# A change to a kernel

A Trainium2 kernel in Tile for eight cores. Each change is traced through the code before it is run; then its result is given, and at the end why.

## The reference

~~~python
import math
import jax, jax.numpy as jnp
from jax import lax
import numpy as np
D_MODEL = 2048
BATCH = 1
SEQ = 512
DEPTH = 1
HEAD_DIM = 128
MIX_WIDTH = D_MODEL
A_HEADS = MIX_WIDTH // (2 * HEAD_DIM)
B_HEADS = MIX_WIDTH // (2 * HEAD_DIM)
A_WIDTH = A_HEADS * HEAD_DIM
B_WIDTH = B_HEADS * HEAD_DIM
DIFF_DIM = HEAD_DIM // 2
IN_WIDTH = 3 * A_WIDTH + 3 * B_WIDTH
DILATED_CONFIGS = ((128, 1), (512, 4), (2048, 16))
ROPE_THETA = 500000.0
ROPE_FRACTION = 4
D_FF = ((-(-8 * D_MODEL // 3) + 255) // 256) * 256
Q_BLOCK = 128
RMS_EPS = 1e-6
SUBLN_EPS = 1e-5
NEG_INF = -1e30
kernel_name = 'hybrid_dilated_diff_attn_encoder_block'
def rmsnorm(x, g, eps=RMS_EPS):
    xf = x.astype(jnp.float32)
    y = xf * lax.rsqrt(jnp.mean(xf * xf, axis=-1, keepdims=True) + eps)
    return (y * g.astype(jnp.float32)).astype(x.dtype)
def rope_tables(seq, rot_dim):
    inv_freq = ROPE_THETA ** (-jnp.arange(0, rot_dim, 2, dtype=jnp.float32) / rot_dim)
    ang = jnp.arange(seq, dtype=jnp.float32)[:, None] * inv_freq[None, :]
    return jnp.cos(ang), jnp.sin(ang)
def rope(x, cos, sin):
    r2 = cos.shape[-1]
    shape = (x.shape[1],) + (1,) * (x.ndim - 3) + (r2,)
    c, s = cos.reshape(shape), sin.reshape(shape)
    x1, x2 = x[..., :r2], x[..., r2:2 * r2]
    return jnp.concatenate([x1 * c - x2 * s, x2 * c + x1 * s, x[..., 2 * r2:]], axis=-1).astype(x.dtype)
def dilated_branch(q, k, v, dil, half):
    B, S, H, Dh = q.shape
    L = S // dil
    nb = -(-L // half)
    Lp = nb * half
    def by_residue(a):
        return a.reshape(B, L, dil, H, Dh).transpose(0, 2, 3, 1, 4)
    qs = jnp.pad(by_residue(q), ((0, 0), (0, 0), (0, 0), (0, Lp - L), (0, 0))).reshape(B, dil, H, nb, half, Dh)
    kpad = ((0, 0), (0, 0), (0, 0), (half, Lp - L + half), (0, 0))
    kp = jnp.pad(by_residue(k), kpad).reshape(B, dil, H, nb + 2, half, Dh)
    vp = jnp.pad(by_residue(v), kpad).reshape(B, dil, H, nb + 2, half, Dh)
    def band(a):
        return jnp.concatenate([a[:, :, :, :-2], a[:, :, :, 1:-1], a[:, :, :, 2:]], axis=4)
    kb, vb = band(kp), band(vp)
    s = jnp.einsum('brhnqe,brhnke->brhnqk', qs, kb, preferred_element_type=jnp.float32) * (Dh ** -0.5)
    blk = jnp.arange(nb)[:, None, None]
    qa = jnp.arange(half)[None, :, None]
    kj = jnp.arange(3 * half)[None, None, :]
    kpos = blk * half - half + kj
    dist = kj - half - qa
    mask = (jnp.abs(dist) <= half) & (kpos >= 0) & (kpos < L)
    s = jnp.where(mask, s, NEG_INF)
    m = jnp.max(s, axis=-1, keepdims=True)
    p = jnp.exp(s - m)
    den = jnp.sum(p, axis=-1)
    o = jnp.einsum('brhnqk,brhnke->brhnqe', p, vb.astype(jnp.float32)) / den[..., None]
    lse = m[..., 0] + jnp.log(den)
    o = o.reshape(B, dil, H, Lp, Dh)[:, :, :, :L].transpose(0, 3, 1, 2, 4).reshape(B, S, H, Dh)
    lse = lse.reshape(B, dil, H, Lp)[:, :, :, :L].transpose(0, 3, 1, 2).reshape(B, S, H)
    return o, lse
def dilated_attention(q, k, v):
    outs, lses = [], []
    for window, dil in DILATED_CONFIGS:
        o, lse = dilated_branch(q, k, v, dil, window // (2 * dil))
        outs.append(o)
        lses.append(lse)
    w = jax.nn.softmax(jnp.stack(lses, axis=0), axis=0)
    return jnp.einsum('gbsh,gbshe->bshe', w, jnp.stack(outs, axis=0))
def diff_attention(q, k, v, lam):
    B, S, H, _, d = q.shape
    nqb = S // Q_BLOCK
    qb = q.reshape(B, nqb, Q_BLOCK, H, 2, d).transpose(1, 0, 3, 4, 2, 5)
    kt = k.transpose(0, 2, 3, 1, 4)
    vt = v.transpose(0, 2, 1, 3)
    def one_block(qblk):
        s = jnp.einsum('bhcqe,bhcke->bhcqk', qblk, kt, preferred_element_type=jnp.float32) * (d ** -0.5)
        p = jax.nn.softmax(s, axis=-1)
        a = p[:, :, 0] - lam * p[:, :, 1]
        return jnp.einsum('bhqk,bhke->bhqe', a, vt.astype(jnp.float32))
    o = lax.map(one_block, qb)
    return o.transpose(1, 0, 3, 2, 4).reshape(B, S, H, 2 * d)
def setup_float32(seed: int = 0) -> dict:
    key = jax.random.key(0)
    ks = jax.random.split(key, 11)
    f32 = jnp.float32
    def dense(k, shape):
        return jax.random.normal(k, shape, f32) * (shape[-2] ** -0.5)
    def gain(k, shape):
        return 1.0 + 0.02 * jax.random.normal(k, shape, f32)
    return {
        'x': jax.random.normal(ks[0], (BATCH, SEQ, D_MODEL), f32),
        'norm_attn': gain(ks[1], (DEPTH, D_MODEL)),
        'w_in': dense(ks[2], (DEPTH, D_MODEL, IN_WIDTH)),
        'lambda_qk': 0.1 * jax.random.normal(ks[3], (DEPTH, 4, DIFF_DIM), f32),
        'subln': gain(ks[4], (DEPTH, 2 * DIFF_DIM)),
        'w_out': dense(ks[5], (DEPTH, MIX_WIDTH, D_MODEL)),
        'norm_ffn': gain(ks[6], (DEPTH, D_MODEL)),
        'w_gate': dense(ks[7], (DEPTH, D_MODEL, D_FF)),
        'w_up': dense(ks[8], (DEPTH, D_MODEL, D_FF)),
        'w_down': dense(ks[9], (DEPTH, D_FF, D_MODEL)),
        'norm_final': gain(ks[10], (D_MODEL,)),
    }
def reference_float32(x, norm_attn, w_in, lambda_qk, subln, w_out, norm_ffn, w_gate, w_up, w_down, norm_final):
    B, S, _ = x.shape
    cos_a, sin_a = rope_tables(S, HEAD_DIM // ROPE_FRACTION)
    cos_b, sin_b = rope_tables(S, DIFF_DIM // ROPE_FRACTION)
    splits = [A_WIDTH, 2 * A_WIDTH, 3 * A_WIDTH, 3 * A_WIDTH + B_WIDTH, 3 * A_WIDTH + 2 * B_WIDTH]
    for l in range(DEPTH):
        h = rmsnorm(x, norm_attn[l])
        proj = h @ w_in[l]
        qa, ka, va, qb, kb, vb = jnp.split(proj, splits, axis=-1)
        qa = rope(qa.reshape(B, S, A_HEADS, HEAD_DIM), cos_a, sin_a)
        ka = rope(ka.reshape(B, S, A_HEADS, HEAD_DIM), cos_a, sin_a)
        va = va.reshape(B, S, A_HEADS, HEAD_DIM)
        ya = dilated_attention(qa, ka, va).astype(x.dtype).reshape(B, S, A_WIDTH)
        lam_init = 0.8 - 0.6 * math.exp(-0.3 * l)
        lq = lambda_qk[l].astype(jnp.float32)
        lam = jnp.exp(jnp.sum(lq[0] * lq[1])) - jnp.exp(jnp.sum(lq[2] * lq[3])) + lam_init
        qb = rope(qb.reshape(B, S, B_HEADS, 2, DIFF_DIM), cos_b, sin_b)
        kb = rope(kb.reshape(B, S, B_HEADS, 2, DIFF_DIM), cos_b, sin_b)
        vb = vb.reshape(B, S, B_HEADS, 2 * DIFF_DIM)
        yb = diff_attention(qb, kb, vb, lam)
        yb = (rmsnorm(yb, subln[l], SUBLN_EPS) * (1.0 - lam_init)).astype(x.dtype).reshape(B, S, B_WIDTH)
        x = x + jnp.concatenate([ya, yb], axis=-1) @ w_out[l]
        h = rmsnorm(x, norm_ffn[l])
        x = x + (jax.nn.silu(h @ w_gate[l]) * (h @ w_up[l])) @ w_down[l]
    return rmsnorm(x, norm_final)
_drawn_inputs = setup_float32
def setup_float32(seed=0):
    import zlib
    import numpy as np
    out = dict(_drawn_inputs(seed))
    spreads = {}
    factors = {'norm_attn': 2.67,
     'lambda_qk': 8.0,
     'subln': 5.097,
     'norm_ffn': 4.218,
     'norm_final': 2.864}
    for name, (base, spread) in spreads.items():
        noise = np.random.default_rng([zlib.crc32(name.encode()), seed]).standard_normal(out[name].shape)
        drawn = base * np.exp(spread * noise) if base else spread * noise
        out[name] = __import__('jax').numpy.asarray(drawn.astype(out[name].dtype))
    for name, factor in factors.items():
        out[name] = (out[name] * factor).astype(out[name].dtype)
    return out
def setup_inputs():
    return {k: jnp.asarray(v).astype(jnp.bfloat16) for k, v in setup_float32(0).items()}
def reference(**inputs):
    out = reference_float32(**{k: v.astype(jnp.float32) for k, v in inputs.items()})
    return jax.tree.map(lambda v: v.astype(jnp.bfloat16), out)
~~~

## The kernel

This version passes the check below. Parts that the changes do not touch are left out, as marked.

~~~python
import numpy as np
import ml_dtypes
import concourse.bass as bass
from concourse import mybir
from concourse.kernels.custom_comms.mesh import tile_mesh_einops_device
from contextlib import ExitStack
BF = mybir.dt.bfloat16
F32 = mybir.dt.float32
F16 = mybir.dt.float16
U16 = mybir.dt.uint16
ALU = mybir.AluOpType
ACT = mybir.ActivationFunctionType
AX = mybir.AxisListType
ENG = mybir.EngineType
G8 = [list(range(8))]
CORES = ("core_a", "core_b", "hbm")
S, D, HD, FF = 512, 2048, 128, 704
NT = S // 128
NK = D // 128
TOE = 2 * S - 128
XS = 16.0
def input_shard_spec():
    return {
        "w_out": (None, None, CORES),
        "norm_ffn": (None, CORES),
        "w_gate": (None, None, CORES),
        "w_up": (None, None, CORES),
        "w_down": (None, None, CORES),
        "norm_final": (CORES,),
    }
# ... lines 31 to 60 left out
PLAN = """
# ... lines 62 to 78 left out
    def __init__(self, eng, fn, deps, take, free):
        self.opts = eng if isinstance(eng, dict) else {eng: None}
        self.fn, self.deps, self.take, self.free = fn, deps, take, free
        self.done = None
class Order:
    def __init__(self, slots):
        self.ops = []
        self.slots = slots
        self.at = {n: i for r in slots.values() for i, n in enumerate(r) if n}
        self.freed_by = {}
    def add(self, eng, cost, fn, deps=(), prio=0.0, take=(), free=(), use=()):
        self.ops.append(Op(eng, fn, deps, take, free))
        return self.ops[-1]
# ... lines 92 to 113 left out
def kernel(tc, ins, outs):
# ... lines 115 to 120 left out
    logc_d = nc.inline_tensor(logc_np, name="logc_tab")
    pid = nc.sync.partition_id()
    x = ins["x"][0]
    w_in = ins["w_in"][0]
    def after(ins_, dep):
        tc.add_manual_dep(
            ins_.ins,
            dep.ins.name,
            mybir.DependencyInfo(mybir.DependencyClass.Sync, mybir.DependencyReason.DATA),
            reason="pace",
        )
    class Exchange:
        def __init__(self, dsts):
            self.cm = tc.collective(replica_groups=G8, shared_outs=dsts, sems=len(dsts))
            self.cc = self.cm.__enter__()
            self.sems, self.left = list(self.cc.sems), len(dsts)
        def send(self, pairs):
            incs = [
                self.cc.remote_dma_broadcast_einops(
                    dst, src, remote_sem=self.sems[i], repeat="R " + p + " -> S " + p.replace(" ", " R ", 1)
                )
                for i, (dst, src, p) in enumerate(pairs)
            ]
            for inc, (dst, _, _) in zip(incs, pairs):
                self.cc.wait_inc(self.sems.pop(0), inc, acquire=[dst])
            self.left -= len(pairs)
            if not self.left:
                self.cm.__exit__(None, None, None)
    with ExitStack() as es:
        pool = es.enter_context(tc.sbuf_pool(name="pers", bufs=1))
        ps = es.enter_context(tc.psum_pool(name="ps", bufs=1))
        banks = {"g": [ps.tile([128, 512], F32, name=f"g{i}") for i in range(6)]}
        banks["pt"] = [ps.tile([128, 512], F32, name="pt")]
        banks["oy"] = [ps.tile([128, 512], F32, name="oy")]
        NSLOT = {"g": 6, "pt": 2, "oy": 4}
        turn = dict.fromkeys(NSLOT, 0)
        def slot(tag, i, shape, dt):
            n = int(np.prod(shape[1:]))
            if tag == "g":
                bank, at = banks[tag][i], 0
            else:
                bank, at = banks[tag][0], i * (2048 // mybir.dt.size(dt) // NSLOT[tag])
            full = bank[:] if dt == F32 else bank[:].bitcast(dt)
            t = full[0 : shape[0], at : at + n]
            return t.rearrange("p (a b) -> p a b", a=shape[1]) if len(shape) == 3 else t
        def pst(shape, dt, tag):
            i = turn[tag]
            turn[tag] = (i + 1) % NSLOT[tag]
            return slot(tag, i, shape, dt)
        att_es, early_es = ExitStack(), ExitStack()
        qp = att_es.enter_context(tc.sbuf_pool(name="att", bufs=1, side="right"))
        ep = early_es.enter_context(tc.sbuf_pool(name="early", bufs=1))
        es.enter_context(tc.manual_schedule(engines={ENG.PE, ENG.SP, ENG.Activation, ENG.DVE}))
        ident = pool.tile([128, 128], BF, name="ident")
        xc = [ep.tile([128, NT, 256], BF, name="xc", tag="xc", bufs=4) for _ in range(8)]
        xsrc = x.rearrange("(t p) (c d) -> c p t d", p=128, c=8)
        wB = ep.tile([128, NK, 3, 128], BF, name="wB")
        wA = ep.tile([128, NK, 2, 128], BF, name="wA")
        wAv = ep.tile([128, NK, 128], BF, name="wAv")
        wv = w_in.rearrange("(k p) (i h e) -> k p i h e", p=128, i=6, h=8)
        def load_w(k, dst, i0, i1):
            nc.sync.dma_start(
                out=dst[:, k, :, :], in_=wv[k, :, i0:i1, bass.ds(pid, 1), :].rearrange("p i h e -> p (i h) e")
            )
        def load_v(k):
            nc.sync.dma_start(
                out=wAv[:, k : k + 4, :],
                in_=wv[k : k + 4, :, 2, bass.ds(pid, 1), :].rearrange("k p h e -> p k (h e)"),
            )
        nc.scalar.dma_start(out=ident[:], in_=ident_d[:, :])
        nc.sync.dma_start(out=xc[0][:], in_=xsrc[0])
        gn = pool.tile([18, 128], BF, name="gn")
        nc.scalar.dma_start(out=gn[0:16, :], in_=ins["norm_attn"][0].rearrange("(k p) -> k p", p=128))
        nc.scalar.dma_start(out=gn[16:18, :], in_=ins["norm_ffn"][0].rearrange("(k p) -> k p", p=128))
        xs = pool.tile([128, NT, 256], BF, name="xs")
        rope_t = ep.tile([128, 4, S], F16, name="rope_t")
        perm = pool.tile([128, 3, 128], F16, name="perm")
        lamt = pool.tile([128, 4, 64], BF, name="lamt")
        subg = pool.tile([128, 128], BF, name="subg")
        gfin = pool.tile([128, 256], BF, name="gfin")
        logc = qp.tile([128, TOE], F32, name="logc")
        wo_sb = qp.tile([128, 16, 256], BF, name="wo_sb")
        for c in range(8):
            load_w(2 * c, wB, 3, 6)
            load_w(2 * c + 1, wB, 3, 6)
            if c < 7:
                nc.sync.dma_start(out=xc[c + 1][:], in_=xsrc[c + 1])
        for i, width in ((0, 128), (2, 64)):
            nc.gpsimd.memset(rope_t[:, i, :], float(width) ** -0.25)
            nc.gpsimd.memset(rope_t[:, i + 1, :], 0.0)
        for c in range(2):
            nc.sync.dma_start(out=rope_t[64 * c : 64 * c + 16, 2:4, :], in_=rope_d[16 * c : 16 * c + 16, 2:4, :])
        for k in range(0, NK, 4):
            for i in (1, 0):
                nc.sync.dma_start(
                    out=wA[:, k : k + 4, i, :],
                    in_=wv[k : k + 4, :, i, bass.ds(pid, 1), :].rearrange("k p h e -> p k (h e)"),
                )
            if k == 0:
                nc.sync.dma_start(out=perm[:], in_=perm_d[:, :, :])
                nc.sync.dma_start(out=rope_t[0:32, 0:2, :], in_=rope_d[:, 0:2, :])
            if k == 8:
                nc.sync.dma_start(out=lamt[:], in_=ins["lambda_qk"][0].partition_broadcast(128))
                nc.sync.dma_start(out=subg[:], in_=ins["subln"][0].partition_broadcast(128))
        for k in range(0, NK, 4):
            load_v(k)
        nc.sync.dma_start(
            out=xs[:],
            in_=x.rearrange("(t p) (c d) -> p t c d", p=128, c=8)[:, :, bass.ds(pid, 1), :].rearrange(
                "p t c d -> p (t c) d"
            ),
        )
        nc.sync.dma_start(out=logc[:], in_=logc_d[:, :])
        nc.sync.dma_start(out=gfin[:], in_=ins["norm_final"][:].partition_broadcast(128))
        paced, depth = [], [4]
        def load(dst, src):
            d = nc.sync.dma_start(out=dst, in_=src)
            if len(paced) >= depth[0]:
                after(d, paced[-depth[0]])
            paced.append(d)
        wos = ins["w_out"][0].rearrange("(k p) c -> p k c", p=128)
        for k in (8, 12, 0, 4):
            load(wo_sb[:, k : k + 4, :], wos[:, k : k + 4, :])
        wgu_src = {n: ins[n][0].rearrange("(k p) c -> p k c", p=128) for n in ("w_gate", "w_up")}
        wgu = [pool.tile([128, NK, 2, w], BF, name=f"wgu{c}") for c, w in enumerate((256, 448))]
        def load_gu(c, ks=(0, 4, 8, 12)):
            for i, n in enumerate(("w_gate", "w_up")):
                for k in ks:
                    load(wgu[c][:, k : k + 4, i, :], wgu_src[n][:, k : k + 4, 256 * c : (256, 704)[c]])
        def gu_w(c, i, w, k):
            if c == 0:
                return wgu[0][:, k, w, 128 * i : 128 * i + 128]
            if c + i == 3:
                return F["wmix"][:, k, :, :].rearrange("p w f -> p (w f)")
            at = 256 * c - 256 + 128 * i
            return wgu[1][:, k, w, at : at + 128]
        load_gu(0, (0, 4))
        depth[0] = 3
        warm = pool.tile([128, 128], BF, name="warm")
        nc.vector.memset(warm[:], 0.0)
        epst = pool.tile([128, 2], F32, name="epst")
        nc.vector.memset(epst[:, 0:1], 1e-6)
        nc.vector.memset(epst[:, 1:2], 1e-6 / XS**2)
        ones16 = pool.tile([128, 128], F16, name="ones16")
        nc.vector.memset(ones16[:], 1.0)
        onesb = pool.tile([128, 128], BF, name="onesb")
        nc.vector.memset(onesb[:], 1.0)
        nc.scalar.preload_act_table_set("natural_log_exp_and_others")
        def rsqrt(ss, n, eps, name):
            t = pool.tile(list(ss.shape), F32, name=name + "_m", tag=name + "_m", bufs=4)
            nc.scalar.activation(t[:], ss, ACT.Ln, scale=1.0 / n, bias=eps)
            r = pool.tile(list(ss.shape), F32, name=name, tag=name, bufs=4)
            nc.scalar.activation(r[:], t[:], ACT.Exp, scale=-0.5)
            return r
        for i in range(26):
            nc.tensor.matmul(slot("oy", 3, [128, 128], F32), warm[:], warm[:], start=True, stop=True)
        gps = pst([128, 18], BF, "oy")
        nc.tensor.transpose(gps, gn[:], ident[0:18, 0:18])
        gaf = pool.tile([128, 18], F32, name="gaf")
        nc.vector.tensor_scalar(gaf[:, 0:16], gps[:, 0:16], 1.0 / XS, None, ALU.mult)
        nc.vector.tensor_copy(gaf[:, 16:18], gps[:, 16:18])
        hT = ep.tile([128, NK, S], F16, name="hT")
        def make_h(k):
            pt = slot("g", 4 + k % 2, [128, NT, 128], BF)
            for t in range(NT):
                nc.tensor.transpose(pt[:, t, :], xc[k // 2][:, t, (k % 2) * 128 : (k % 2) * 128 + 128], ident[:])
            src = pt.rearrange("p t c -> p (t c)")
            if k % 2 == 0:
                nc.vector.tensor_scalar(hT[:, k, :], src, gaf[:, k : k + 1], None, ALU.mult)
            else:
                nc.scalar.activation(hT[:, k, :], src, ACT.Copy, scale=gaf[:, k : k + 1])
        acc3 = [slot("g", 0, [128, S], F32), slot("g", 1, [128, 256], F32), slot("g", 2, [128, NT, 128], F32)]
        def mm_v(acc, h, k):
            for t in range(NT):
                nc.tensor.matmul(
                    acc[:, t, :],
                    hT[:, k, t * 128 : (t + 1) * 128],
                    wB[:, k, 2, :] if h else wAv[:, k, :],
                    start=k == 0 and t == 0,
                    stop=k == NK - 1 and t == NT - 1,
                    skip_group_check=True,
                )
        h2 = [[pool.tile([128, 8, 256], BF, name=f"h2_{i}{j}") for j in range(2)] for i in range(2)]
        sqj = [h2[1][i][:, 0, :] for i in range(2)]
        ssall = pool.tile([128, 8, NT], F32, name="ssall")
        idh = ep.tile([128, 128], F16, name="idh")
        nc.vector.tensor_copy(idh[:], ident[:])
        def sum_squares(c, t):
            part, acc = xc[c][:, t, :], ssall[:, c, t : t + 1]
            if t % 2 == 0:
                nc.scalar.activation(sqj[0], part, ACT.Square, accum_out=acc)
            else:
                nc.vector.tensor_tensor_reduce(sqj[1], part, part, 1.0, 0.0, ALU.mult, ALU.add, acc)
        ss1 = pool.tile([128, NT], F32, name="ss1")
        rbc1 = ep.tile([128, S], F16, name="rbc1")
        dg1 = ep.tile([128, NT, 128], F16, name="dg1")
        tabs = ep.tile([128, 4, S], F16, name="tabs")
        lsum = pool.tile([128, 2], F32, name="lsum")
        ljunk = pool.tile([128, 64], F32, name="ljunk")
        lexp = pool.tile([128, 2], F32, name="lexp")
        nlam = pool.tile([128, 1], F32, name="nlam")
        subgf = pool.tile([128, 128], F32, name="subgf")
        def mk_tab(i):
            nc.vector.tensor_tensor(tabs[:, i, :], rope_t[:, i, :], rbc1[:], ALU.mult)
        make_h(0)
        make_h(1)
        for k in range(NK):
            nc.tensor.matmul(acc3[0], wB[:, k, 1, :], hT[:, k, :], start=k == 0, stop=k == NK - 1)
            nc.tensor.matmul(acc3[1], wB[:, k, 0, :], hT[:, k, 0:256], start=k == 0, stop=k == NK - 1)
            mm_v(acc3[2], 1, k)
            if k + 2 < NK:
                make_h(k + 2)
            if k == 0:
                for t in range(NT):
                    sum_squares(0, t)
            if k + 2 < NK:
                for t in range(2 * (k % 2), 2 * (k % 2) + 2):
                    sum_squares(k // 2 + 1, t)
        v = {h: qp.tile([128, NT, 128], BF, name=f"v{h}") for h in (0, 1)}
        yT = {h: [qp.tile([128, 256], BF, name=f"yT{h}{i}") for i in range(2)] for h in (0, 1)}
        yall = {h: [qp.tile([128, 8, 256], BF, name=f"yall{h}{i}") for i in range(2)] for h in (0, 1)}
        xT = pool.tile([128, 2, S], BF, name="xT")
        xg2 = pool.tile([128, 2, S], F32, name="xg2")
        ssa = [pool.tile([128, 8, 2], F32, name=f"ssa{i}") for i in range(2)]
        hg = [pool.tile([128, 2, 256], BF, name=f"hg{i}") for i in range(2)]
        ex = {0: Exchange([yall[1][0][:], yall[0][0][:], h2[0][0][:], h2[0][1][:], ssa[0][:]])}
        T = {}
        def sb(name, shape, dt, bufs=1):
            pl = ep if name[:2] in ("ra", "u0", "u1") else qp
            T[name] = t = pl.tile(shape, dt, name=name.split("/")[0], tag=name.split("/")[0], bufs=bufs)
            return t
        od = Order({"g": ["acc0", "acc1", "acc2", None, None, None], "pt": [None] * 2, "oy": [None] * 4})
        for i in range(3):
            T[f"acc{i}"] = acc3[i]
        def ps_(name, shape, dt, tag):
            T[name] = slot(tag, od.at[name], shape, dt)
            return T[name]
        def add_rs1():
            R = {}
            def red():
                nc.vector.tensor_reduce(ss1[:], ssall[:].rearrange("p r t -> p t r"), AX.X, ALU.add)
            def rs():
                R["rs1"] = rsqrt(ss1[:], D * XS**2, epst[:, 1:2], "rs1")
            def dg():
                for t in range(NT):
                    nc.vector.tensor_scalar(dg1[:, t, :], idh[:], R["rs1"][:, t : t + 1], None, ALU.mult)
            def rb():
                p = ps_("rb", [128, S], F32, "g")
                nc.tensor.matmul(p, ones16[:], dg1[:].rearrange("p t j -> p (t j)"), start=True, stop=True)
            r = od.add("DVE", 0.12, red, [], prio=-20)
            r1 = od.add("ACT", 0.43, rs, [r], prio=-20)
            r = od.add("DVE", 0.65, dg, [r1], prio=-20)
            r = od.add("PE", 0.27, rb, [r], prio=-20, take=[("g", "rb")])
            both = {"ACT": 0.48, "DVE": 0.6}
            return R, r1, od.add(both, 0, lambda e, nm: cp(e, nm, rbc1[:], T["rb"]), [r], prio=-20, free=["rb"])
        def cp(e, nm, dst, src):
            return (e.copy if nm == "ACT" else e.tensor_copy)(dst, src)
        R, o_rs1, o_rbc1 = add_rs1()
        tab_ops = {}
        def add_tab(i, prio):
            tab_ops[i] = od.add("DVE", 0.33, lambda: mk_tab(i), [o_rbc1], prio=prio)
# ... lines 382 to 385 left out
        def lam1():
            for i in range(2):
                nc.vector.tensor_tensor_reduce(
                    ljunk[:], lamt[:, 2 * i, :], lamt[:, 2 * i + 1, :], 1.0, 0.0, ALU.mult, ALU.add, lsum[:, i : i + 1]
                )
            nc.vector.tensor_scalar(subgf[:], subg[:], 0.8, None, ALU.mult)
        l1 = od.add("DVE", 0.5, lam1, [od.add("NONE", 4.5, lambda: None)], prio=-5)
        l2 = od.add("ACT", 0.1, lambda: nc.scalar.activation(lexp[:], lsum[:], ACT.Exp), [l1], prio=5)
# ... lines 394 to 401 left out
        def add_rope(n, segs, acc, deps, prio):
            W = sum(w for _, _, w in segs)
# ... lines 404 to 407 left out
            def raw(e, nm):
                cp(e, nm, sb(raw_n, [128, S], F16)[:, 0:W], T[acc])
            def u():
                t = sb(u_n, [128, 2, S], F16)
                for (head, r0, w), o_ in zip(segs, at):
                    for i in range(2):
                        nc.vector.tensor_tensor(
                            t[:, i, o_ : o_ + w],
                            T[raw_n][:, o_ : o_ + w],
                            tabs[:, 2 * head + i, r0 : r0 + w],
                            ALU.mult,
                        )
            def rot():
                p = ps_(f"rot/{n}", [128, W], F32, "g")
                t = T[u_n]
                for (head, _, w), o_ in zip(segs, at):
                    nc.tensor.matmul(
                        p[:, o_ : o_ + w],
                        perm[:, head, :],
                        t[:, 1, o_ : o_ + w],
                        start=o_ == 0,
                        stop=o_ + w == W,
                        skip_group_check=True,
                    )
            def o():
                nc.vector.tensor_tensor(sb(n, [128, W], F16)[:], T[f"rot/{n}"], T[u_n][:, 0, 0:W], ALU.add)
            both = {"ACT": 0.06 + 0.42 * f, "DVE": 0.07 + 0.53 * f}
            ropes.append(n)
            r = od.add(both, 0, raw, deps + rope_ends[-2:-1], prio=prio, free=[acc])
            tabs_ = [tab_ops[2 * h + i] for h in {h for h, _, _ in segs} for i in range(2)]
            r = od.add("DVE", 0.13 * len(segs) + 0.54 * f, u, [r] + tabs_, prio=prio)
            r = od.add("PE", 0.27 * f, rot, [r], prio=prio, take=[("g", f"rot/{n}")])
            rope_ends.append(od.add("DVE", 0.07 + 0.53 * f, o, [r], prio=prio, free=[f"rot/{n}"]))
            return rope_ends[-1]
        okB = add_rope("kB", [(1, 0, S)], "acc0", [], -6)
        oqB = add_rope("qB", [(1, 0, 256)], "acc1", [], -5)
        def add_evac_v(h, acc, deps, prio):
            def f(e, nm):
                if nm == "DVE":
                    e.tensor_tensor(v[h][:], T[acc], R["rs1"][:].unsqueeze(2).to_broadcast([128, NT, 128]), ALU.mult)
                else:
                    for t in range(NT):
                        e.activation(v[h][:, t, :], T[acc][:, t, :], ACT.Copy, scale=R["rs1"][:, t : t + 1])
            return [od.add({"DVE": 0.62, "ACT": 1.0}, 0, f, deps + [o_rs1], prio=prio, free=[acc])]
        def mm_half(acc, w, k, h, first, last):
            nc.tensor.matmul(
                acc, w, hT[:, k, 256 * h : 256 * h + 256], start=first, stop=last, skip_group_check=True
            )
        def p_k(k):
            nc.tensor.matmul(T["aK"], wA[:, k, 1, :], hT[:, k, :], start=k == 0, stop=k == NK - 1)
        def p_q0(k):
            mm_half(T["aQ0"], wA[:, k, 0, :], k, 0, k == 0, k == NK - 1)
        def p_v(k):
            mm_v(T["aV"], 0, k)
        def p_q1(k):
            mm_half(T["aQ1"][:, 0:256], wA[:, k, 0, :], k, 1, k == 0, False)
            mm_half(T["aQ1"][:, 256:512], wB[:, k, 0, :], k, 1, False, k == NK - 1)
        proj = {}
        def add_proj(n, shape, f, k, cost, prio):
            def g():
                if k == 0:
                    ps_(n, shape, F32, "g")
                f(k)
            d = ([proj[n]] if n in proj else []) + ([landed[n, k]] if (n, k) in landed else [])
            proj[n] = od.add("PE", cost, g, d, prio=prio, take=[("g", n)] if k == 0 else [])
        landed = {}
        for k in range(NK):
            at = max(0, -0.2 + 1.46 * (k // 4)) + 0.45 * (k > 3) + 0.4 * (k > 11)
            if k % 4 == 0:
                landed["aK", k] = od.add("NONE", at, lambda: None)
                landed["aQ0", k] = od.add("NONE", at + 0.73, lambda: None)
            if k % 4 == 0:
                landed["aV", k] = od.add("NONE", 6.6 + 0.73 * (k // 4), lambda: None)
        for k in range(NK):
            add_proj("aK", [128, S], p_k, k, 0.265, 1000 + k)
            add_proj("aQ0", [128, 256], p_q0, k, 0.132, 1000 + k)
        for k in range(NK):
            add_proj("aV", [128, NT, 128], p_v, k, 0.265, 1500)
        for k in range(NK):
            add_proj("aQ1", [128, S], p_q1, k, 0.265, 1510)
        pv0 = proj["aV"]
        okA = add_rope("kA", [(0, 0, S)], "aK", [proj["aK"]], 2)
        oqA = add_rope("qA", [(0, 0, 256)], "aQ0", [proj["aQ0"]], 3)
        oq1 = add_rope("q1", [(0, 256, 256), (1, 256, 256)], "aQ1", [proj["aQ1"]], 49)
        ovB = add_evac_v(1, "acc2", [], 8)
        ovA = add_evac_v(0, "aV", [pv0], 9)
        def small(name):
            return sb(name, [128, 1], F32, 4)
        pv_ops = {}
        def add_T(n, src, deps, prio):
            mine_, before = f"pts{n[0]}{int(n[1]) % 2}/{n}", n[0] + str(int(n[1]) - 2)
            def tr():
                p = ps_(f"pT/{n}", [128, NT, 128], BF, "pt")
                for kb in range(NT):
                    nc.tensor.transpose(p[:, kb, :], T[src][:, kb * 128 : (kb + 1) * 128], ident[:])
            def ev(e, nm):
                cp(e, nm, sb(mine_, [128, NT, 128], BF)[:], T[f"pT/{n}"])
            r = od.add("PE", 0.27, tr, deps, prio=prio, take=[("pt", f"pT/{n}")])
            r = [r] + ([pv_ops[before]] if before in pv_ops else [])
            return od.add({"ACT": 0.48, "DVE": 0.33}, 0, ev, r, prio=prio, free=[f"pT/{n}"])
        def add_PV(n, h, deps, prio):
            def f():
                o = ps_(f"o/{n}", [128, 128], F32, "oy")
                for kb in range(NT):
                    nc.tensor.matmul(o, T[f"pts{n[0]}{int(n[1]) % 2}/{n}"][:, kb, :], v[h][:, kb, :], start=kb == 0, stop=kb == NT - 1)
            pv_ops[n] = od.add("PE", 0.27, f, deps, prio=prio, take=[("oy", f"o/{n}")])
            return pv_ops[n]
        def add_Y(n, h, t, deps, prio):
            def f():
                nc.tensor.transpose(ps_(f"yp/{n}", [128, 128], BF, "oy"), T[f"y/{n}"][:], ident[:])
            def g(e, nm):
                last = cp(e, nm, yT[h][t // 2][:, (t % 2) * 128 : (t % 2) * 128 + 128], T[f"yp/{n}"])
                if h == 0 and t == 1:
                    at = len(paced)
                    load_gu(0, (8, 12))
                    after(paced[at], last)
            r = od.add("PE", 0.07, f, deps, prio=prio, take=[("oy", f"yp/{n}")])
            return od.add({"ACT": 0.16, "DVE": 0.16}, 0, g, [r], prio=prio, free=[f"yp/{n}"])
        def add_AG(fn, cost, deps, prio):
            r = od.add("CC", 0.2, fn, deps, prio=prio)
            return od.add("DQ", cost, lambda: None, [r], prio=prio)
        def add_B(t, prio):
# ... lines 530 to 532 left out
            def sc():
                for c in range(2):
                    cs = slice(c * 64, c * 64 + 64)
                    p = ps_(f"s{c}/{n}", [128, S], F32, "g")
                    nc.tensor.matmul(p, T[qn][cs, qs], T["kB"][cs, :], start=True, stop=True)
            s0 = od.add("PE", 0.27, sc, [oqB if t < 2 else oq1, okB], prio=prio, take=[("g", f"s0/{n}"), ("g", f"s1/{n}")])
            ex = []
            for c in range(2):
                def mx(c=c):
                    nc.vector.tensor_reduce(small(f"nm{c}/{n}")[:], T[f"s{c}/{n}"], AX.X, ALU.max, negate=True)
                def e(c=c):
                    nc.scalar.activation(
                        sb(f"p{c}/{n}", [128, S], BF, 4)[:],
                        T[f"s{c}/{n}"],
                        ACT.Exp,
                        bias=T[f"nm{c}/{n}"][:],
                        accum_out=small(f"d{c}/{n}")[:],
                    )
                m = od.add("DVE", 0.6, mx, [s0], prio=prio)
                ex.append(od.add("ACT", 0.66, e, [m], prio=prio, free=[f"s{c}/{n}"]))
            def comb():
                d0, d1 = T[f"d0/{n}"], T[f"d1/{n}"]
                r1, cc = small(f"r1/{n}"), small(f"cc/{n}")
                nc.vector.reciprocal(r1[:], d1[:])
                nc.vector.tensor_scalar(cc[:], d0[:], r1[:], nlam[:], ALU.mult, ALU.mult)
                a = sb(f"a/{n}", [128, S], BF, 4)
                nc.vector.scalar_tensor_tensor(a[:], T[f"p1/{n}"][:], cc[:], T[f"p0/{n}"][:], ALU.mult, ALU.add)
                nc.vector.tensor_scalar(small(f"e/{n}")[:], d0[:], d0[:], 1e-5, ALU.mult, ALU.mult)
            r = od.add("DVE", 1.32, comb, ex + [l3], prio=prio)
            r = add_T(n, f"a/{n}", [r], prio)
            r = add_PV(n, 1, [r] + ovB, prio)
            def sq():
                jk = sb(f"jk/{n}", [128, 128], BF, 2)
                nc.scalar.activation(jk[:], T[f"o/{n}"], ACT.Square, accum_out=small(f"ss/{n}")[:])
                T[f"m/{n}"] = rsqrt(T[f"ss/{n}"][:], HD, T[f"e/{n}"][:], "mB")
            def y():
                nc.vector.scalar_tensor_tensor(
                    sb(f"y/{n}", [128, 128], BF, 8)[:], T[f"o/{n}"], T[f"m/{n}"][:], subgf[:], ALU.mult, ALU.mult
                )
            r = od.add("ACT", 0.71, sq, [r], prio=prio, use=[f"o/{n}"])
            r = od.add("DVE", 0.26, y, [r, l1], prio=prio, free=[f"o/{n}"])
            return add_Y(n, 1, t, [r], prio)
        def add_A(t, prio):
            n = f"A{t}"
            def sc():
                p = ps_(f"s/{n}", [128, S], F32, "g")
                nc.tensor.matmul(p, T["qA" if t < 2 else "q1"][:, (t % 2) * 128 : (t % 2) * 128 + 128], T["kA"][:], start=True, stop=True)
            def mx():
                at = S - 128 - 128 * t
# ... lines 582 to 590 left out
                )
                nc.vector.tensor_scalar(small(f"nm/{n}")[:], T[f"mx/{n}"][:], -1.0, None, ALU.mult)
            def e():
                nc.scalar.activation(
                    sb(f"p/{n}", [128, S], BF, 4)[:],
                    T[f"sm/{n}"][:],
                    ACT.Exp,
                    bias=T[f"nm/{n}"][:],
                    accum_out=small(f"d/{n}")[:],
                )
            r = od.add("PE", 0.27, sc, [oqA if t < 2 else oq1, okA], prio=prio, take=[("g", f"s/{n}")])
# ... lines 602 to 606 left out
            def y(e, nm):
                t = sb(f"y/{n}", [128, 128], BF, 8)
                if nm == "DVE":
                    e.tensor_scalar(t[:], T[f"o/{n}"], T[f"r/{n}"][:], None, ALU.mult)
                else:
                    e.activation(t[:], T[f"o/{n}"], ACT.Copy, scale=T[f"r/{n}"][:])
# ... lines 613 to 619 left out
        def add_ag(i, deps):
            for h in (1, 0):
                ag[h, i] = add_AG(
                    lambda h=h: ex[i].send([(yall[h][i][:], yT[h][i][:], "p s")]),
                    1.5 if i == 0 else 4.0,
                    [ys[h, 2 * i], ys[h, 2 * i + 1]] + deps,
                    10 * i - h,
                )
        def mm_wo(head, h, j, r0, r1):
            for r in range(r0, r1):
                nc.tensor.matmul(
                    T[f"wo{h}{j}"],
                    wo_sb[:, head * 8 + r, j * 128 : (j + 1) * 128],
                    yall[head][h][:, r, :],
                    start=head == 1 and r == 0,
                    stop=head == 0 and r == 7,
                )
        def add_xT(j):
            def tr():
                p = ps_(f"xTp{j}", [128, NT, 128], BF, "pt")
                for t in range(NT):
                    nc.tensor.transpose(p[:, t, :], xs[:, t, j * 128 : (j + 1) * 128], ident[:])
            def xcp(e, nm):
                cp(e, nm, xT[:, j, :], T[f"xTp{j}"].rearrange("p t c -> p (t c)"))
            def mul():
                nc.vector.tensor_scalar(xg2[:, j, :], xT[:, j, :], gaf[:, 16 + j : 17 + j], None, ALU.mult)
            r = od.add("NONE", 9.2, lambda: None)
            r = od.add("PE", 0.27, tr, [r], prio=-1, take=[("pt", f"xTp{j}")])
            r = od.add({"ACT": 0.48, "DVE": 0.33}, 0, xcp, [r], prio=-1, free=[f"xTp{j}"])
            return od.add("DVE", 0.4, mul, [r], prio=-1)
# ... lines 650 to 654 left out
                    def f(h=h, j=j, q=q):
                        if q == 0:
                            ps_(f"wo{h}{j}", [128, 256], F32, "g")
                        mm_wo(1, h, j, 2 * q, 2 * q + 2)
# ... lines 659 to 663 left out
        F = {}
        def close_early():
            early_es.close()
            F["p"] = fp = es.enter_context(tc.sbuf_pool(name="ffn1", bufs=1, reuse_waits="tile"))
            F["rbc2"] = fp.tile([128, S], F32, name="rbc2")
            F["x1T"] = fp.tile([128, 2, S], F32, name="x1T")
            F["x1s"] = fp.tile([128, 2, S], F16, name="x1s")
            F["id16"] = fp.tile([128, 128], F16, name="id16")
            F["wmix"] = fp.tile([128, NK, 2, 64], BF, name="wmix")
            F["actg0"] = [fp.tile([128, 8, w], BF, name=f"actg0{c}") for c, w in enumerate(AW)]
            nc.vector.tensor_scalar(F["id16"][:], ident[:], XS, None, ALU.mult)
        AW = (512, 512, 384)
        closed = od.add("DVE", 0.15, close_early, [pv0, oqA, oq1, okA, oqB, okB, tab_ops[0], tab_ops[1], tab_ops[2], tab_ops[3]], prio=30)
        def ft(name, shape, dt, bufs=2):
            F[name] = t = F["p"].tile(shape, dt, name=name.split("/")[0], tag=name.split("/")[0], bufs=bufs)
            return t
        h2ag, rb_ops, arrive = {}, [], {}
        def add_out(h, p):
# ... lines 682 to 684 left out
            for j in range(2):
                def hgf(j=j):
                    last = nc.vector.scalar_tensor_tensor(
                        hg[h][:, j, :], T[f"wo{h}{j}"], gaf[:, 16 + j : 17 + j], xg2[:, j, hs], ALU.mult, ALU.add
                    )
                    if h == 0 and j == 1:
                        at = len(paced)
                        load_gu(1)
                        after(paced[at], last)
                r = od.add("PE", 1.06, lambda j=j: mm_wo(0, h, j, 0, 8), [r, ag[0, h]], prio=p)
                hgs.append(od.add("DVE", 0.4, hgf, [r, oxT[j]], prio=p, use=[f"wo{h}{j}"]))
            for j in range(2):
                send = lambda j=j: ex[h].send([(h2[h][j][:], hg[h][:, j, :], "p s")])
                h2ag[h, j] = add_AG(send, (2.0 if j == 0 else 1.6) if h == 0 else 3.0, [hgs[j]], p + j)
            if h == 0:
                arrive[0] = od.add("NONE", 10.2, lambda: None, hgs)
                arrive[1] = od.add("NONE", 6.2, lambda: None, [arrive[0]])
            def x1f():
                for j in range(2):
                    nc.vector.tensor_tensor(F["x1T"][:, j, hs], T[f"wo{h}{j}"], xT[:, j, hs], ALU.add)
            def sqf():
                nc.scalar.activation(ft(f"sq2/{h}", [128, 2, 256], BF)[:], F["x1T"][:, :, hs], ACT.Square)
# ... lines 707 to 718 left out
            def sspf():
                nc.scalar.copy(ft(f"ssp/{h}", [128, 2], F32)[:], T[f"ss2p{h}"])
            def agf():
                ex[h].send([(ssa[h][:], F[f"ssp/{h}"][:], "p t")])
                if h == 0:
                    ex[1] = Exchange(
                        [yall[1][1][:], yall[0][1][:], h2[1][0][:], h2[1][1][:], ssa[1][:]]
                        + [F["actg0"][c][:] for c in range(3)]
                    )
            def redf():
                nc.vector.tensor_reduce(
                    ft(f"ss2/{h}", [128, 2], F32)[:], ssa[h][:].rearrange("p r t -> p t r"), AX.X, ALU.add
                )
            def rsf():
                F[f"rs2/{h}"] = rsqrt(F[f"ss2/{h}"][:], D, epst[:, 0:1], "rs2")
            def dgf():
                rs = F[f"rs2/{h}"]
                hi, lo = ft(f"hi2/{h}", [128, 2], BF), ft(f"lo2/{h}", [128, 2], F32)
                hif = ft(f"hif2/{h}", [128, 2], F32)
                nc.vector.tensor_copy(hi[:], rs[:])
                nc.vector.tensor_copy(hif[:], hi[:])
                nc.vector.tensor_tensor(lo[:], rs[:], hif[:], ALU.subtract)
                dg = ft(f"dg2/{h}", [128, 2, 2, 128], BF)
                for i, part in enumerate((hif, lo)):
                    for tt in range(2):
                        nc.vector.tensor_scalar(dg[:, i, tt, :], ident[:], part[:, tt : tt + 1], None, ALU.mult)
            def bcf():
                p = ps_(f"rb2{h}", [128, 256], F32, "pt")
                for i in range(2):
                    nc.tensor.matmul(
                        p, onesb[:], F[f"dg2/{h}"][:, i].rearrange("p t j -> p (t j)"), start=i == 0, stop=i == 1
                    )
            def rbf():
                nc.scalar.copy(F["rbc2"][:, hs], T[f"rb2{h}"])
# ... lines 753 to 766 left out
        def mm_gu(a, h, c, i, w, n0, n1):
            for n in range(n0, n1):
                j, r = n // 8, n % 8
                nc.tensor.matmul(
                    a, gu_w(c, i, w, 2 * r + j), h2[h][j][:, r, :], start=n == 0, stop=n == NK - 1
                )
# ... lines 773 to 776 left out
            def s1():
                nc.vector.tensor_tensor(ft(f"g1{key[2]}/" + key, [128, 256], F32, 1)[0:n], g, rb[0:n, :], ALU.mult)
            def s2():
                e = ft(f"sg{key[2]}/" + key, [128, 256], F32, 1)
                nc.scalar.activation(e[0:n], F[f"g1{key[2]}/" + key][0:n], ACT.Exp, scale=-1.0)
                nc.scalar.activation(e[0:n], e[0:n], ACT.Ln, bias=1.0)
                nc.scalar.activation(e[0:n], e[0:n], ACT.Exp, scale=-1.0)
            def s3():
                u1 = ft(f"u1{key[2]}/" + key, [128, 256], F32, 1)
                nc.vector.tensor_tensor(u1[0:n], u, rb[128 - n : 128, :], ALU.mult)
                nc.vector.tensor_tensor(u1[0:n], u1[0:n], F[f"g1{key[2]}/" + key][0:n], ALU.mult)
            def s4():
                sg, u1 = F[f"sg{key[2]}/" + key], F[f"u1{key[2]}/" + key]
                if n == 128:
                    nc.vector.tensor_tensor(mine[:, i * 256 : i * 256 + 256], sg[:], u1[:], ALU.mult)
                else:
                    for o in range(2):
                        os_ = slice(o * 128, o * 128 + 128)
                        nc.vector.tensor_tensor(
                            mine[o * 64 : o * 64 + 64, 256:384], sg[0:64, os_], u1[0:64, os_], ALU.mult
                        )
            return s1, s2, s3, s4
        def mine_tile(c):
            return F["p"].tile([128, AW[c]], BF, name="mine", tag=f"mine{c}", bufs=1 if c == 2 else 2)
        def mix(w):
            def f(e, nm):
                cp(e, nm, F["wmix"][:, :, w, :], wgu[1][:, :, w, 384:448])
            return od.add({"DVE": 0.6, "ACT": 0.95}, 0, f, [arrive[w], closed], prio=4000)
        mixes = [mix(w) for w in range(2)]
        last, done, acts = None, {}, []
# ... lines 807 to 813 left out
                def f(c=c, i=i, w=w, n0=n0, n1=n1, key=key):
                    if n0 == 0:
                        ps_("GU"[w] + key, [128, 256], F32, "g")
                    mm_gu(T["GU"[w] + key], 0, c, i, w, n0, n1)
# ... lines 818 to 826 left out
                def mk(step, c=c, i=i, key=key, mixed=mixed):
                    def f():
                        if step == 0:
                            if f"mine{c}" not in F:
                                F[f"mine{c}"] = mine_tile(c)
                            g, u = (T["G" + key][0:64], T["G" + key][64:128]) if mixed else (T["G" + key], T["U" + key])
                            F["act" + key] = act_ops(0, c, i, g, u, F[f"mine{c}"])
                        F["act" + key][step]()
                    return f
# ... lines 836 to 840 left out
            def agf(c=c):
                ex[1].send([(F["actg0"][c][:], F[f"mine{c}"][:], "p f")])
# ... lines 843 to 846 left out
        fp = F["p"]
        dp = es.enter_context(tc.sbuf_pool(name="ffn2", bufs=1, side="right", reuse_waits="tile"))
        wd = dp.tile([128, 8, 5, 256], BF, name="wd")
        wd6 = dp.tile([128, 8, 256], BF, name="wd6")
# ... lines 851 to 856 left out
        actg = [F["actg0"], [dp.tile([128, 8, w], BF, name=f"actg1{c}") for c, w in enumerate(AW)]]
# ... lines 858 to 875 left out
        fins = [dp.tile([128, 8, 258], U16, name=f"fin{i}")[:] for i in range(3)]
        fin_last = dp.tile([128, 8, 2, 130], U16, name="fin3")
# ... lines 878 to 880 left out
        def finish(t, po, c0, c1, parts):
            w = c1 - c0
            pay = dp.tile([128, 258], U16, name="pay", tag="pay", bufs=2)
            sq = dp.tile([128, 256], BF, name="sq3", tag="sq3", bufs=2)
# ... lines 885 to 894 left out
            elif c1 < 256:
                rest(NT - 2, held[0])
                bias = dp.tile([128, 1], F32, name="bias3")
# ... lines 898 to 904 left out
        def total(part):
            f, a, b = part
            ss3 = dp.tile([128, 1], F32, name="ss3", tag="ss3", bufs=4)
            nc.vector.tensor_reduce(
                ss3[:], f[:, :, b - a : b - a + 2].bitcast(F32).rearrange("p r o -> p (r o)"), AX.X, ALU.add
            )
            return ss3
        def rest(t, parts, bias=None):
            r3 = rsqrt(total(parts[-1])[:], D, epst[:, 0:1] if bias is None else bias, "r3")
            o = dp.tile([128, 8, 256], BF, name="o", tag="o", bufs=2)
            for i, (r0, r1) in enumerate(((0, 3), (3, 6), (6, 8)) if t == NT - 1 else ((0, 4), (4, 8))):
# ... lines 916 to 919 left out
                nc.vector.tensor_scalar(dst, src.bitcast(BF), r3[:], None, ALU.mult)
                def store(r0=r0, r1=r1, q=nc.scalar if t == NT - 1 and i == 1 else nc.sync):
                    return q.dma_start(
                        out=out[0, t * 128 : (t + 1) * 128, 256 * r0 : 256 * r1],
                        in_=o[:, r0:r1].rearrange("p r f -> p (r f)"),
                    )
# ... lines 926 to 975 left out
~~~

## The check

Each version is built for the chip and then run in the instruction-level simulator with its race detector on. The run must end, and the outputs must be finite and agree with the reference within bounds. A version can fail by a data race, a semaphore race, a deadlock, NaN or inf, wrong values, a read of memory that it has not written, or a refusal by the build. The simulator fills memory that was never written with NaN and refuses most reads of bytes that still belong to an earlier tile. Tile gives a tile its slot at its first write; tiles of one tag take their slots in the order in which the code first writes them, while other ready work may be reordered; a deadlock over slots is found when the kernel is built.

## Change 1, to the kernel above

~~~diff
--- before.py
+++ after.py
@@ -172,7 +172,12 @@
         ep = early_es.enter_context(tc.sbuf_pool(name="early", bufs=1))
         es.enter_context(tc.manual_schedule(engines={ENG.PE, ENG.SP, ENG.Activation, ENG.DVE}))
         ident = pool.tile([128, 128], BF, name="ident")
-        xc = [ep.tile([128, NT, 256], BF, name="xc", tag="xc", bufs=4) for _ in range(8)]
+        xc = [ep.tile([128, NT, 256], BF, name=f"xc{c}") for c in range(4)]
+        h2 = [[pool.tile([128, 8, 256], BF, name=f"h2_{i}{j}") for j in range(2)] for i in range(2)]
+        xo = h2[1][0][:, 1:3, :].rearrange("p a (b c) -> p (a b) c", c=128)
+        pay = h2[1][1][:, 1:4, :].rearrange("p a c -> p (a c)").bitcast(U16)[:, 0 : S + 8]
+        hx = ep.tile([128, 8, S + 8], U16, name="hx")
+        exh = Exchange([hx[:]])
         xsrc = x.rearrange("(t p) (c d) -> c p t d", p=128, c=8)
         wB = ep.tile([128, NK, 3, 128], BF, name="wB")
         wA = ep.tile([128, NK, 2, 128], BF, name="wA")
@@ -189,7 +194,13 @@
             )
         nc.scalar.dma_start(out=ident[:], in_=ident_d[:, :])
         nc.sync.dma_start(out=xc[0][:], in_=xsrc[0])
-        gn = pool.tile([18, 128], BF, name="gn")
+        nc.sync.dma_start(
+            out=xo, in_=x.rearrange("(t p) (c d) -> p t c d", p=128, d=128)[:, :, bass.ds(pid + 8, 1), :].rearrange("p t c d -> p (t c) d")
+        )
+        gn = pool.tile([19, 128], BF, name="gn")
+        nc.sync.dma_start(
+            out=gn[18:19, :], in_=ins["norm_attn"][0].rearrange("(k p) -> k p", p=128)[bass.ds(pid + 8, 1), :]
+        )
         nc.scalar.dma_start(out=gn[0:16, :], in_=ins["norm_attn"][0].rearrange("(k p) -> k p", p=128))
         nc.scalar.dma_start(out=gn[16:18, :], in_=ins["norm_ffn"][0].rearrange("(k p) -> k p", p=128))
         xs = pool.tile([128, NT, 256], BF, name="xs")
@@ -203,7 +214,7 @@
         for c in range(8):
             load_w(2 * c, wB, 3, 6)
             load_w(2 * c + 1, wB, 3, 6)
-            if c < 7:
+            if c < 3:
                 nc.sync.dma_start(out=xc[c + 1][:], in_=xsrc[c + 1])
         for i, width in ((0, 128), (2, 64)):
             nc.gpsimd.memset(rope_t[:, i, :], float(width) ** -0.25)
@@ -274,12 +285,15 @@
             return r
         for i in range(26):
             nc.tensor.matmul(slot("oy", 3, [128, 128], F32), warm[:], warm[:], start=True, stop=True)
-        gps = pst([128, 18], BF, "oy")
-        nc.tensor.transpose(gps, gn[:], ident[0:18, 0:18])
-        gaf = pool.tile([128, 18], F32, name="gaf")
+        gps = pst([128, 19], BF, "oy")
+        nc.tensor.transpose(gps, gn[:], ident[0:19, 0:19])
+        gaf = pool.tile([128, 19], F32, name="gaf")
         nc.vector.tensor_scalar(gaf[:, 0:16], gps[:, 0:16], 1.0 / XS, None, ALU.mult)
         nc.vector.tensor_copy(gaf[:, 16:18], gps[:, 16:18])
-        hT = ep.tile([128, NK, S], F16, name="hT")
+        nc.vector.tensor_scalar(gaf[:, 18:19], gps[:, 18:19], 1.0 / XS, None, ALU.mult)
+        hT = ep.tile([128, 8, S], F16, name="hT")
+        def ht(k):
+            return hT[:, k, :] if k < 8 else hx[:, k - 8, 0:S].bitcast(F16)
         def make_h(k):
             pt = slot("g", 4 + k % 2, [128, NT, 128], BF)
             for t in range(NT):
@@ -294,15 +308,14 @@
             for t in range(NT):
                 nc.tensor.matmul(
                     acc[:, t, :],
-                    hT[:, k, t * 128 : (t + 1) * 128],
+                    ht(k)[:, t * 128 : (t + 1) * 128],
                     wB[:, k, 2, :] if h else wAv[:, k, :],
                     start=k == 0 and t == 0,
                     stop=k == NK - 1 and t == NT - 1,
                     skip_group_check=True,
                 )
-        h2 = [[pool.tile([128, 8, 256], BF, name=f"h2_{i}{j}") for j in range(2)] for i in range(2)]
         sqj = [h2[1][i][:, 0, :] for i in range(2)]
-        ssall = pool.tile([128, 8, NT], F32, name="ssall")
+        ssall = pool.tile([128, 5, NT], F32, name="ssall")
         idh = ep.tile([128, 128], F16, name="idh")
         nc.vector.tensor_copy(idh[:], ident[:])
         def sum_squares(c, t):
@@ -311,6 +324,15 @@
                 nc.scalar.activation(sqj[0], part, ACT.Square, accum_out=acc)
             else:
                 nc.vector.tensor_tensor_reduce(sqj[1], part, part, 1.0, 0.0, ALU.mult, ALU.add, acc)
+        def send_own():
+            pt = slot("g", 3, [128, NT, 128], BF)
+            for t in range(NT):
+                nc.tensor.transpose(pt[:, t, :], xo[:, t, :], ident[:])
+            for t in range(NT):
+                acc = pay[:, S + 2 * t : S + 2 * t + 2].bitcast(F32)
+                nc.scalar.activation(sqj[0][:, 0:128], xo[:, t, :], ACT.Square, accum_out=acc)
+            nc.vector.tensor_scalar(pay[:, 0:S].bitcast(F16), pt.rearrange("p t c -> p (t c)"), gaf[:, 18:19], None, ALU.mult)
+            exh.send([(hx[:], pay, "p f")])
         ss1 = pool.tile([128, NT], F32, name="ss1")
         rbc1 = ep.tile([128, S], F16, name="rbc1")
         dg1 = ep.tile([128, NT, 128], F16, name="dg1")
@@ -323,17 +345,18 @@
         def mk_tab(i):
             nc.vector.tensor_tensor(tabs[:, i, :], rope_t[:, i, :], rbc1[:], ALU.mult)
         make_h(0)
+        send_own()
         make_h(1)
         for k in range(NK):
-            nc.tensor.matmul(acc3[0], wB[:, k, 1, :], hT[:, k, :], start=k == 0, stop=k == NK - 1)
-            nc.tensor.matmul(acc3[1], wB[:, k, 0, :], hT[:, k, 0:256], start=k == 0, stop=k == NK - 1)
+            nc.tensor.matmul(acc3[0], wB[:, k, 1, :], ht(k), start=k == 0, stop=k == NK - 1)
+            nc.tensor.matmul(acc3[1], wB[:, k, 0, :], ht(k)[:, 0:256], start=k == 0, stop=k == NK - 1)
             mm_v(acc3[2], 1, k)
-            if k + 2 < NK:
+            if k + 2 < 8:
                 make_h(k + 2)
             if k == 0:
                 for t in range(NT):
                     sum_squares(0, t)
-            if k + 2 < NK:
+            if k + 2 < 8:
                 for t in range(2 * (k % 2), 2 * (k % 2) + 2):
                     sum_squares(k // 2 + 1, t)
         v = {h: qp.tile([128, NT, 128], BF, name=f"v{h}") for h in (0, 1)}
@@ -358,6 +381,9 @@
         def add_rs1():
             R = {}
             def red():
+                nc.vector.tensor_reduce(
+                    ssall[:, 4, :], hx[:, :, S : S + 8].bitcast(F32).rearrange("p r t -> p t r"), AX.X, ALU.add
+                )
                 nc.vector.tensor_reduce(ss1[:], ssall[:].rearrange("p r t -> p t r"), AX.X, ALU.add)
             def rs():
                 R["rs1"] = rsqrt(ss1[:], D * XS**2, epst[:, 1:2], "rs1")
@@ -451,10 +477,10 @@
             return [od.add({"DVE": 0.62, "ACT": 1.0}, 0, f, deps + [o_rs1], prio=prio, free=[acc])]
         def mm_half(acc, w, k, h, first, last):
             nc.tensor.matmul(
-                acc, w, hT[:, k, 256 * h : 256 * h + 256], start=first, stop=last, skip_group_check=True
+                acc, w, ht(k)[:, 256 * h : 256 * h + 256], start=first, stop=last, skip_group_check=True
             )
         def p_k(k):
-            nc.tensor.matmul(T["aK"], wA[:, k, 1, :], hT[:, k, :], start=k == 0, stop=k == NK - 1)
+            nc.tensor.matmul(T["aK"], wA[:, k, 1, :], ht(k), start=k == 0, stop=k == NK - 1)
         def p_q0(k):
             mm_half(T["aQ0"], wA[:, k, 0, :], k, 0, k == 0, k == NK - 1)
         def p_v(k):
~~~

### Trace

**1. The hunks in order.**
- Buffers: `xc` becomes four separate tiles. `h2` is created earlier. `xo` and `pay` are views of `h2[1][0]` rows 1 to 2 and `h2[1][1]` rows 1 to 3. `hx` is `[128, 8, 520]` U16 in `ep`, and `exh` is a one-semaphore exchange over it.
- Loads: `xo` and `gn[18:19]` are loaded at index `pid + 8`. `gn` has 19 rows.
- The x loads stop at `xc[3]`.
- `gps` and `gaf` gain a column. `hT` shrinks to 8 chunks, and `ht(k)` picks `hT` or `hx`.
- `mm_v` reads `ht(k)`. `ssall` has 5 rows.
- `send_own` uses PSUM bank g3, ACT, DVE and the exchange.
- The projection loop builds chunks 2 to 7 only.
- `red` sums the `hx` tails into `ssall[:, 4, :]`.
- `mm_half` and `p_k` read `ht(k)`.

**2. Indices across cores.** Does `hx[:, r]` hold chunk 8+r? `xo` splits 2048 columns with `d=128`, so c runs 0 to 15. Core 0 takes 8, core 3 takes 11 and core 7 takes 15, all in range. The pattern `"p f"` becomes `R p f -> S p R f`, so rank r fills `hx[:, r, :]`. `ht(8)` reads `hx[:,0]`, `ht(11)` reads `hx[:,3]` and `ht(15)` reads `hx[:,7]`. The gain row is `pid + 8` of the same (16, 128) view, and it becomes `gaf[:, 18:19]` scaled by 1/XS, as chunks 0 to 15 are. The chunk numbering agrees.

**3. View shapes and alignment.** `h2[1][0][:, 1:3, :]` is 2×256 = 512 elements, rearranged to `[128, 4, 128]`, which matches four row tiles. `pay` has 768 elements available and takes 520. `S + 2*t` in U16 is byte 1024 + 4t past a 512-byte row offset, so the F32 view is 4-byte aligned. In `hx` a row is 1040 bytes and the tail starts at 1024; both divide by 4. The tail gives `[128, 8, 4]` F32, rearranged to `[128, 4, 8]` and reduced to `[128, 4]`, the shape of `ssall[:, 4, :]`. `sqj` uses row 0 of each tile, disjoint from rows 1 to 3. Nothing overlaps.

**4. Is every byte written before its read?** In `pay`, elements 0 to 511 come from the DVE `tensor_scalar`, and 512 to 519 from four `accum_out` writes of two elements each. The send follows all five. `ssall` rows: k=0 fills row 0 for t 0 to 3; k=0 and 1 fill row 1; k=2 and 3 fill row 2; k=4 and 5 fill row 3. At k=6 the guard `k + 2 < 8` is false. Row 4 comes from `red`, just before the total. `make_h(7)` reads `xc[3]`, the last one loaded. All five rows are complete, covering columns 0 to 1023 locally and 1024 to 2047 remotely.

**5. The odd transpose width.** `gps` is now `[128, 19]` in bf16. The Trainium skill's PSUM page says that a 2-byte PE transpose writes pairs, and that an odd count zeroes the half-word after the last element. Pair 9 starts at element 18, an even slot, so column 18 lands in its own half and only column 19 is zeroed. Slot oy 0 spans 256 elements and nobody reads column 19. The VectorE read at byte 36 is element-aligned. The printed lines and the skill give no rule against the width, which leaves a small doubt about a builder check, but the values are right.

**6. PSUM banks.** `send_own` uses bank g3. The accumulators hold g0, g1 and g2, and `make_h` alternates g4 and g5. `od` starts with index 3 as `None`, so g3 can be taken later; the bank tile carries the dependency from the DVE read of `pt` to the next PE write. ACT squares read SBUF `xo`, not the bank. Operands are legal: DVE reads one PSUM input and writes SBUF.

**7. Can engines wait in a circle?** PE order is `make_h(0)`, four transposes of `xo`, `make_h(1)`, then the k loop. ACT order has the `send_own` squares before the first odd `make_h`. DVE scales `pay` between chunk 0 and later work. None of these precedes the send while needing `hx`. The first need of `hx` is the PE at k=8. SP issues `xo` and the gain row straight after `xc[0]`, with no wait on compute. The later `load` pacing waits only on earlier loads, so even a send issued behind SP's work would proceed. Every core reaches its send without a peer's payload, so the cycle does not form.

**8. Readiness of `hx` and its semaphore.** Could a peer write `hx` too early, or could `ex[0]` reuse the semaphore while `exh` is still waited on? `hx` is named in `shared_outs` when `exh` is entered, before any use, and has no earlier owner. `wait_inc(self.sems.pop(0), inc, acquire=[dst])` ties the arrival to the tile, so the PE reads and `red` depend on it. With one destination `left` reaches 0 and `__exit__` runs after that wait. `ex[0]` is entered only later in the program, with its own `sems` request. The two collectives do not nest. How the exit guards a reused number is inside `tc.collective`, so a small risk stays there.

**9. Reuse of the borrowed bytes.** The remote send reads `pay` while `h2[1][1]` later becomes a destination of `ex[1]`. `ex[1]` names `h2[1][0][:]` and `h2[1][1][:]` in its `shared_outs` and is built only in `agf` after the last send of `ex[0]`. The core's earlier accesses to those tiles, `xo` and `pay` among them, are in Tile's history for that tile. `ex[0]` names `h2[0][...]` only, so its arrivals do not touch the views.

**10. Freeing `hx`.** `close_early` depends on `pv0`, `oqA`, `oq1`, `okA`, `oqB` and `okB`, which cover the PE reads through `aV`, `aQ0`, `aQ1`, `aK` and the first loop. The `red` read precedes `rbc1`, hence all `tab_ops`. All remote writes to `hx` landed before those reads. `ffn1` opens with `reuse_waits="tile"`.

**11. Space.** `hT` drops from 16384 to 8192 bytes per partition and `hx` adds 8320, a net 128 bytes. `xc` stays at 4 × 2048, `h2` only moves, and `gaf` adds 4 bytes. The total cannot be formed with lines left out; the growth is slight.

**12. Numerics and left-out lines.** The remote half is F16 with the same gain and scale as before. Left-out parts of `add_A`, `add_out`, `rest` and the others cannot be checked for other uses of `hT`; the printed projection readers all go through `ht`.

**13. Weighing.** No certain fault was found. The riskiest new access is the PE read of `hx` at k=8, closed by `wait_inc` with `acquire=[dst]`; next is the borrowed `pay`, closed by the entry of `ex[1]` after `ex[0]`. Residual doubt lies in the extra collective and the 19-wide transpose. The forecast is that the version should pass.

Verdict before the run: it passes the check (chance of passing: 74 in 100).

### Result

The version passed the check.

## Why change 1 passed

A near version produced NaN or inf:

~~~text
concourse.bass_interp.WorkerFailure: Worker process crashed during simulation: 4 (exit code 1), 7 (exit code 1)
Worker 4 raised bass_rust.NonfiniteError: h2_11_126 has 8 nan elements, 0.01201923076923077%
(The other workers' errors are in this exception's `raised`, and on stderr.)
~~~

From that version to this one:

~~~diff
--- before.py
+++ after.py
@@ -176,6 +176,6 @@
         h2 = [[pool.tile([128, 8, 256], BF, name=f"h2_{i}{j}") for j in range(2)] for i in range(2)]
         xo = h2[1][0][:, 1:3, :].rearrange("p a (b c) -> p (a b) c", c=128)
-        pay = h2[1][1][:, 1:4, :].rearrange("p a c -> p (a c)").bitcast(F16)[:, 0 : S + 8]
-        hx = ep.tile([128, 8, S + 8], F16, name="hx")
+        pay = h2[1][1][:, 1:4, :].rearrange("p a c -> p (a c)").bitcast(U16)[:, 0 : S + 8]
+        hx = ep.tile([128, 8, S + 8], U16, name="hx")
         exh = Exchange([hx[:]])
         xsrc = x.rearrange("(t p) (c d) -> c p t d", p=128, c=8)
@@ -294,5 +294,5 @@
         hT = ep.tile([128, 8, S], F16, name="hT")
         def ht(k):
-            return hT[:, k, :] if k < 8 else hx[:, k - 8, 0:S]
+            return hT[:, k, :] if k < 8 else hx[:, k - 8, 0:S].bitcast(F16)
         def make_h(k):
             pt = slot("g", 4 + k % 2, [128, NT, 128], BF)
@@ -332,5 +332,5 @@
                 acc = pay[:, S + 2 * t : S + 2 * t + 2].bitcast(F32)
                 nc.scalar.activation(sqj[0][:, 0:128], xo[:, t, :], ACT.Square, accum_out=acc)
-            nc.vector.tensor_scalar(pay[:, 0:S], pt.rearrange("p t c -> p (t c)"), gaf[:, 18:19], None, ALU.mult)
+            nc.vector.tensor_scalar(pay[:, 0:S].bitcast(F16), pt.rearrange("p t c -> p (t c)"), gaf[:, 18:19], None, ALU.mult)
             exh.send([(hx[:], pay, "p f")])
         ss1 = pool.tile([128, NT], F32, name="ss1")
~~~

Most fragile is the mixed payload. `send_own` puts 512 F16 values in `pay` and, behind them, four F32 sums of squares as raw bit pairs: `pay[:, S + 2 * t : S + 2 * t + 2].bitcast(F32)`. Read as F16, the low half of an F32 is arbitrary bits; if its exponent field is all ones with a nonzero fraction, it is a NaN. The sums are still finite.

The near version declared `pay` and `hx` as F16. Its message names `h2_11`, the tile that `pay` views, with 8 NaNs at 0.01201923076923077%. That is 8 of 66560, which is 128 × 520: exactly the whole payload operand, so the refusing access is likely the send's read of `pay`; the message does not name the instruction.

The cure is `.bitcast(U16)` on `pay` and `U16` for `hx`. An integer carrier has no NaN, and each access to a part restores its type: `.bitcast(F16)` in `ht` and in the `tensor_scalar` write, `.bitcast(F32)` in the `accum_out` writes and in `red`. The kernel already carried its `fins` and final `pay` as U16. The rule, that the simulator tests float operands for NaN, comes from the message and the stated check. The failure is only about how the bytes are typed.

On a chip. No chip run of this version is shown, and a pass in the simulator leaves that open.

The trace in hindsight. The forecast was right. Steps 3 and 4 decided the layout: sizes, offsets and writers recount correctly, including 1040-byte rows and tails at 1024. One sentence of step 7 is too broad: the pacing inside `load` waits only on earlier loads, but `after(paced[at], last)` also makes the first load of `load_gu(0, (8, 12))` and of `load_gu(1)` wait on compute. Both are written after the send, which does not wait on them, so the conclusion of step 7 stands.

What the trace did not see is why the payload is `U16`: step 3 treats the type only as an alignment matter, and step 12 covers only the F16 half. Step 13 ranks the `hx` read and `wait_inc` as riskiest; that reason is sound. It names `pay`, the tile that broke in the near version, only second and only for the reuse of its bytes, not for its type. The pass settles, for the builder and simulator, the 19-wide transpose of step 5 and the extra exchange of step 8. Steps 11 and 12 leaned on left-out lines. The trace named no fault.

To carry over. When a change packs F32 bit pairs beside 16-bit floats into one message, check that the view through which the whole is read is of an integer type wherever the whole is moved, and that each reader casts its own slice back.
